# A change to a kernel

A Trainium2 kernel in raw Bass. Each change is traced through the code before it is run; then its result is given, and at the end why.

## The inputs

From the reference program:

~~~python
D_MODEL = 1024
BATCH = 1
SEQ = 128
DEPTH = 2
DEC_BATCH = 1
DEC_SEQ = 256
PAST_LEN = 128
GRID_W = 64
RW_HEADS = 4
RW_N = 64
RW_W = RW_HEADS * RW_N
RW_LORA_W = 64
RW_LORA_A = 64
RW_LORA_G = 128
RW_DIR = RW_LORA_W + RW_LORA_A + RW_LORA_G
RW_IN = 3 * RW_W + 2 * RW_DIR
RW_GN_EPS = 64e-5
GLA_HEADS = 4
GLA_DK = 32
GLA_DV = 64
GLA_QK = GLA_HEADS * GLA_DK
GLA_W = GLA_HEADS * GLA_DV
GLA_LORA = 16
GLA_DIR = GLA_LORA + GLA_W
GLA_IN = 2 * GLA_QK + GLA_W + 2 * GLA_DIR
GLA_TAU = 16.0
GLA_CHUNK = 64
DIFF_HEADS = 4
DIFF_D = 64
DIFF_W = DIFF_HEADS * 2 * DIFF_D
DIFF_IN = 3 * DIFF_W
Q_BLOCK = 128
ROPE_BASE = 10000.0
MIX_W = RW_W + GLA_W + DIFF_W
IN_W = RW_IN + GLA_IN + DIFF_IN
D_FF = 2816
N_MOD = 9
LN_EPS = 1e-5
NORM_EPS = 1e-6
ALPHA = (2 * DEPTH) ** 0.25
BETA = (8 * DEPTH) ** -0.25
F32 = jnp.float32
kernel_name = 'hybrid_rwkv7_gla_diffattn_dit_step'
~~~

The reference program's inputs, by name, type and shape:

~~~text
x_prompt: float32 [1, 128, 1024]
x_sample: float32 [1, 256, 1024]
state_rwkv: float32 [1, 2, 2, 4, 64, 64]
state_gla: float32 [1, 2, 2, 4, 32, 64]
cache_diff_k: float32 [1, 2, 128, 4, 128]
cache_diff_v: float32 [1, 2, 128, 4, 128]
c: float32 [1, 1024]
c_ctx: float32 [1024]
w_ada: float32 [2, 1024, 9216]
b_ada: float32 [2, 9216]
ln_g: float32 [2, 3, 1024]
ln_b: float32 [2, 3, 1024]
ffn_w_gate: float32 [2, 2, 1024, 2816]
ffn_w_up: float32 [2, 2, 1024, 2816]
ffn_w_down: float32 [2, 2, 2816, 1024]
w_in: float32 [2, 1024, 3872]
w_out: float32 [2, 1024, 1024]
rw_mu: float32 [2, 2, 1280]
rw_k_k: float32 [2, 256]
rw_k_a: float32 [2, 256]
rw_w0: float32 [2, 2, 256]
rw_w_up: float32 [2, 2, 64, 256]
rw_a0: float32 [2, 2, 256]
rw_a_up: float32 [2, 2, 64, 256]
rw_g_up: float32 [2, 2, 128, 256]
rw_r_k: float32 [2, 2, 4, 64]
rw_gn_g: float32 [2, 2, 256]
rw_gn_b: float32 [2, 2, 256]
gla_a_up: float32 [2, 2, 16, 128]
gla_a_b: float32 [2, 2, 128]
gla_gn_g: float32 [2, 64]
diff_lam: float32 [2, 4, 64]
diff_gn_g: float32 [2, 128]
~~~

## The kernel

This version passes the check below. Parts that the changes do not touch are left out, as marked.

~~~python
import math
from contextlib import ExitStack
import numpy as np
import concourse.bass as bass
from concourse import mybir
F32 = mybir.dt.float32
I32 = mybir.dt.int32
FR = mybir.dt.float32r
ALU = mybir.AluOpType
ACT = mybir.ActivationFunctionType
AX = mybir.AxisListType.X
P = 128
# ... lines 13 to 15 left out
GROUPS = 3
TOK = GROUPS * P
# ... lines 18 to 23 left out
RW_W = 256
# ... lines 25 to 28 left out
GLA_DK = 32
GLA_LORA = 16
GLA_TAU = 16.0
# ... lines 32 to 36 left out
LN_EPS = 1e-5
NORM_EPS = 1e-6
RW_GN_EPS = 64e-5
DECAY = -math.exp(-0.5)
CHUNK = 64
WPAD = TOK + 3
WIN = slice(1, WPAD - 1)
GLA_HALVES = (64, 32, 16)
GLA_BASE = 16
GLA_CLAMP = 80.0
# ... lines 47 to 61 left out
def pcol(g):
    return 1 + P * g + (g > 0)
# ... lines 64 to 111 left out
        one = s // (2 * h) == t // (2 * h)
# ... lines 113 to 115 left out
    one = s // GLA_BASE == t // GLA_BASE
# ... lines 117 to 135 left out
class Line:
    def __init__(self, eng, sem):
        self.eng, self.sem, self.n = eng, sem, 0
    def step(self, ins):
        ins.then_inc(self.sem, 1)
        self.n += 1
    def settle(self):
        self.eng.wait_ge(self.sem, self.n)
    def link(self, ins):
        self.step(ins)
        self.settle()
# ... lines 147 to 157 left out
def trunk_kernel(nc, x_in, c_in, consts, weights, w_ad, par_in, ln_in, row_in, bgate_in, rw_state_in, gla_state_in,
                 kc_in, vc_in, y_out, rw_out, gla_out, k_out, v_out, dumps=None):
    with ExitStack() as ctx:
        def sb(name, shape):
            return ctx.enter_context(nc.sbuf_tensor(name, shape, F32))
        every = []
        def sem(name, lasting=False):
            s = ctx.enter_context(nc.semaphore(name))
            if not lasting:
                every.append(s)
            return s
        ps = [ctx.enter_context(nc.psum_tensor(f"bank{i}", [P, 512], F32)) for i in range(8)]
# ... lines 170 to 190 left out
        def con(name):
            return const[:, CONST[name]]
        ident = con("ident")
# ... lines 194 to 227 left out
        psh = put(10 * WPAD).rearrange("p (i t) -> p i t", i=10)
# ... lines 229 to 238 left out
        praw = put(10 * WPAD).rearrange("p (i t) -> p i t", i=10)
# ... lines 240 to 255 left out
        gz = put(2 * TOK).rearrange("p (d t) -> p d t", d=2)
        ge = put(2 * TOK).rearrange("p (d t) -> p d t", d=2)
# ... lines 258 to 272 left out
        kr = put(2 * 2 * 2 * WPAD).rearrange("p (d i s t) -> p d i s t", d=2, i=2, s=2)
        be = put(2 * 2 * WPAD).rearrange("p (d i t) -> p d i t", d=2, i=2)
        kh = put(2 * 2 * WPAD).rearrange("p (d i t) -> p d i t", d=2, i=2)
        vt = put(GROUPS * RW_W).rearrange("p (g n) -> p g n", g=GROUPS)
# ... lines 277 to 280 left out
        def wide():
            return put(2 * WPAD).rearrange("p (i t) -> p i t", i=2)
        pp, kk, kn, rkd = wide(), wide(), wide(), wide()
        put.at = 0
        sw, sa, cs = wide(), wide(), wide()
# ... lines 286 to 292 left out
        put.at = ffn_mark + 2 * WPAD
# ... lines 294 to 296 left out
        assert put.at <= ffn_mark + 10 * WPAD
# ... lines 298 to 309 left out
        assert put.at <= ffn_mark + 10 * WPAD
# ... lines 311 to 319 left out
        att_max = small[:, 20:24].rearrange("p (b c) -> p b c", b=2)
        att_r = small[:, 24:28].rearrange("p (b c) -> p b c", b=2)
        att_sum = small[:, 28:52].rearrange("p (u c) -> p u c", c=2)
        diff_ss = small[:, 52:64]
        gla_ss = small[:, 64:88]
        gn_mean = small[:, 88:112]
        gn_var = small[:, 112:136]
        bonus = small[:, 136:160]
        diff_gn = lnrow[:, 1, 0:P]
        eps_col = sb("eps_col", [P, 1])
        arrived = [sem(f"arrived{s}") for s in range(RING)]
        used = sem("used")
        x_loaded = sem("x_loaded", True)
        y_stored = sem("y_stored", True)
        par_loaded = sem("par_loaded", True)
        lnrow_loaded = sem("lnrow_loaded", True)
        gate_bias_loaded = sem("gate_bias_loaded", True)
        meeting = sem("meeting")
# ... lines 338 to 407 left out
        rw_loaded = sem("rw_loaded", True)
        gla_silu = sem("gla_silu")
        gla_var = sem("gla_var")
        gla_std = sem("gla_std")
        squares = sem("squares")
# ... lines 413 to 418 stand in the diff
        lora_mm = sem("lora_mm")
        rates_ready = sem("rates_ready")
        cum_ready = sem("cum_ready")
        decay_exp = sem("decay_exp")
        decay_used = sem("decay_used")
# ... lines 424 to 478 left out
        with nc.Block() as block:
            @block.scalar
            def _(sc):
                sc.dma_start(silu_c[:, :, :], c_in).then_inc(x_loaded, 16)
                sc.dma_start(const[:, :], consts).then_inc(x_loaded, 16)
                sc.dma_start(x[:, :, :], x_in).then_inc(x_loaded, 16)
                sc.wait_ge(x_loaded, 16 * FIRST_DMAS)
                sc.activation(silu_c[:, :, :], silu_c[:, :, :], ACT.Silu)
            @block.vector
            def _(ve):
                ve.memset(eps_col[:, :], LN_EPS)
        with nc.Fori(0, DEPTH) as l:
            with nc.Block() as block:
                @block.sync
                def _(sp):
                    rounds = N_CHUNKS // RING
                    def load(n, slot):
                        sp.dma_start(ring[:, slot, :], weights[l, n]).then_inc(arrived[slot], 16)
                    for s in range(RING):
# ... lines 498 to 506 left out
                def _(pe):
                    def chunk(n, turn=0):
                        pe.wait_ge(arrived[n % RING], 16 * (n // RING + 1) + 16 * turn)
                    def modulation(j):
# ... lines 511 to 524 left out
                        for i in range(16):
                            if i % 4 == 0:
                                pe.wait_ge(mod_row_ready, 4 * j + i // 4 + 1)
                            mm = pe.matmul(ps[6][:, 2 * i:2 * i + 2], mod_row[0:2, i * P:i * P + P], ident[0:2, 0:2],
# ... lines 529 to 537 left out
                    def turn_x(j):
                        for k in range(KT):
# ... lines 540 to 542 left out
                            for g in range(GROUPS):
                                if k == 0 and j > 0:
                                    pe.wait_ge(x_ready, GROUPS * (j - 1) + g + 1)
                                mm = pe.transpose(bank[:, g * P:g * P + P], x[:, g, k * P:k * P + P], ident)
# ... lines 547 to 653 left out
                    def attention():
                        for u in range(8):
                            src = (qd if u < 4 else kd)[:, u % 4, P:TOK]
                            pe.matmul(ps[u][:, 0:LAT], con("rope_rot"), src, start=True, stop=True).then_inc(rope_mm, 1)
# ... lines 658 to 671 left out
                        def turn(u):
# ... lines 673 to 675 left out
                            for b in range(1 if u < HEADS else 3):
                                mm = pe.transpose(ps[6][:, b * P:b * P + P], att[:, u % 2, b * P:b * P + P], ident)
# ... lines 678 to 695 left out
                    def gla():
# ... lines 697 to 712 left out
                        for d in range(2):
                            for g in range(GROUPS):
                                mm = pe.transpose(ps[6 + d][:, g * P:g * P + P], g_kl[:, d, g * P:g * P + P], ident)
                            mm.then_inc(gla_keys_mm, 1)
                        pe.wait_ge(gla_keysT, 2)
                        for i in range(GROUPS):
                            for d in range(2):
# ... lines 720 to 733 left out
                                                   skip_group_check=True)
                                mm.then_inc(gla_out_mm, 1)
                                if i < 2:
                                    if i == 1:
                                        pe.wait_ge(gla_state, d + 1)
# ... lines 739 to 756 stand in the diff
                                    mm = pe.matmul(ps[4 * d + 2 * i + part][:, 0:WPAD - 2],
                                                   rw_up[lo:lo + 64, d, i * P:i * P + P],
                                                   psh[lo:lo + 64, 8 + d, WIN], start=True, stop=True)
                            mm.then_inc(lora_mm, 1)
                        for d in range(2):
                            pe.wait_ge(bonus_in, d + 1)
                            for g in range(GROUPS):
                                for i in range(2):
                                    mm = pe.matmul(ps[4 * d][:, 4 * g:4 * g + 4], rkd[:, i, pcol(g):pcol(g) + P],
                                                   r_k[:, d, i, :], start=(i == 0), stop=(i == 1))
                            mm.then_inc(bonus_mm, 1)
                    def rwkv_units():
                        for i in range(GROUPS):
                            for d in range(2):
                                t = slice(pcol(ORDER[d][i]), pcol(ORDER[d][i]) + P)
# ... lines 772 to 780 left out
                            for d in range(2):
                                t = slice(pcol(ORDER[d][i]), pcol(ORDER[d][i]) + P)
# ... lines 783 to 787 left out
                                for hp in range(2):
                                    pe.transpose(ps[4 * d + 3][:, hp * P:hp * P + P], be[:, d, hp, t], ident)
                                    mm = pe.transpose(ps[4 * d + 3][:, 256 + hp * P:256 + hp * P + P], kh[:, d, hp, t], ident)
# ... lines 791 to 809 left out
                            for d in range(2):
                                g = ORDER[d][i]
                                pe.wait_ge(inv_ready, 2 * (RW_LEVELS * i + RW_LEVELS - 1) + d + 1)
                                for h in range(HEADS):
                                    v = vt[:, g, 64 * h:64 * h + 64]
# ... lines 815 to 818 left out
                            for s in range(2):
                                for d in range(2):
                                    lo = 64 * (s if d == 0 else 1 - s)
                                    t = slice(pcol(ORDER[d][i]) + lo, pcol(ORDER[d][i]) + lo + 64)
# ... lines 823 to 914 left out
                def _(sc):
                    own = Line(sc, line_s)
                    def round_unit(stretch, u, place, turn=0, du=0):
# ... lines 918 to 920 left out
                        sc.activation(place, unit_of(FIRST[stretch], u), ACT.Copy).then_inc(w_rounded, 1)
                    def modulation(j):
                        for b in range(4):
                            sc.wait_ge(mod_row_mm, 6 * j + b + 1)
                            sc.activation(mod_row[0:2, b * 512:b * 512 + 512], ps[b][0:2, :],
                                          ACT.Copy).then_inc(mod_row_ready, 1)
                    def gates(j):
                        for c in range(2):
                            for n in range(2):
                                sc.wait_ge(gate_wide, 4 * j + 2 * c + n + 1)
                                sc.activation(gate[:, c, n * 512:n * 512 + 512], ps[4 + 2 * c + n][:, :], ACT.Copy,
                                              scale=1.0 if j == 1 else 0.5).then_inc(gate_ready, 1)
                    def turn_x(j):
# ... lines 934 to 938 left out
                        for k in range(1, KT, 2):
                            sc.wait_ge(turned, KT * j + k + 1)
                            sc.activation(full[:, k, 0:P], ps[1][:, 0:P], ACT.Identity, bias=cond[:, k, 0:1],
                                          scale=cond[:, 8 + k, 0:1])
                            sc.activation(full[:, k, P:TOK], ps[1][:, P:TOK], ACT.Identity, bias=cond[:, k, 1:2],
                                          scale=cond[:, 8 + k, 1:2]).then_inc(turn_odd, 1)
                        for k in range(KT):
# ... lines 946 to 949 left out
                            sc.activation(h_hi[:, k, :], full[:, k, :], ACT.Copy).then_inc(h_rounded, 1)
# ... lines 951 to 969 left out
                    def norm(j):
                        sc.wait_ge(stats_ready, j + 1)
                        sc.activation(ln_r[:, :, 0], ln_mv[:, :, 1], ACT.Sqrt, bias=eps_col[:, 0:1]).then_inc(std_ready, 1)
                        sc.wait_ge(rstd_ready, j + 1)
                        for g in range(GROUPS):
                            sc.activation(x[:, g, :], x[:, g, :], ACT.Identity, bias=ln_r[:, g, 2:3],
                                          scale=ln_r[:, g, 1:2]).then_inc(normed, 1)
                    def project():
# ... lines 978 to 993 left out
                        sc.activation(adT[0:64, :], ps[0][0:64, 0:TOK], ACT.Copy).then_inc(feat_out, 1)
                        for i in range(2 * N_FEAT):
# ... lines 996 to 1001 left out
                            if i < 10:
                                sc.activation(praw[:, i, 1:1 + P], bank[:, 0:P], ACT.Copy)
                                out = praw[:, i, pcol(1):pcol(1) + LAT]
                                src, scale = bank[:, P:TOK], 1.0
                            elif i < 12:
                                out, src, scale = (qg, bank[:, 0:TOK], GLA_DK ** -0.5) if i == 10 else (kg, bank[:, 0:TOK], 1.0)
                            elif i < 20:
                                out, src, scale = (qd if i < 16 else kd)[:, i % 4, :], bank[:, 0:TOK], 1.0
                            sc.activation(out, src, ACT.Copy, scale=scale).then_inc(feat_out, 1)
                        for u in range(GROUPS * N_TOKM):
# ... lines 1012 to 1019 left out
                            sc.activation(out, ps[(2 if q % 2 else 5) + g][:, 0:256], ACT.Copy).then_inc(tokm_out, 1)
                    def attention():
# ... lines 1022 to 1024 left out
                        sc.activation(lam4[:, 2:4], lam4[:, 0:2], ACT.Exp).then_inc(lam_exp, 1)
                        def exponents(u):
# ... lines 1027 to 1030 left out
                            for c in range(2):
                                ins = sc.activation(e_sb[:, u % 2, c, 0:n], ps[2 * (u % 3) + c][:, 0:n], ACT.Exp,
                                                    bias=att_max[:, u % 2, c:c + 1], scale=DIFF_D ** -0.5,
                                                    accum_out=att_sum[:, u, c:c + 1])
                            ins.then_inc(exp_done, 1)
                        def weights_out(u):
# ... lines 1037 to 1040 left out
                            sc.activation(attT[:, u % 2, 0:n], ps[6][:, 0:n], ACT.Copy).then_inc(weightsT_ready, 1)
                        def outputs(u):
# ... lines 1043 to 1046 left out
                            sc.activation(mixed[:, g, 512 + h * P:512 + h * P + P], ps[7][:, 0:P],
                                          ACT.Copy).then_inc(att_out, 1)
# ... lines 1049 to 1052 left out
                                weights_out(i - 2)
                            if i >= 3:
                                outputs(i - 3)
                        sc.wait_ge(att_var, 1)
                        sc.activation(diff_ss, diff_ss, ACT.Sqrt).then_inc(att_std, 1)
                        sc.wait_ge(stored, 32)
# ... lines 1059 to 1068 stand in the diff
                            sc.wait_ge(gla_dist, u + 1)
                            if u % GLA_LEVELS < GLA_LEVELS - 1:
                                own.link(sc.activation(g_exp[:, b, 0, :], g_dist[:, b, :], ACT.Abs))
                                sc.activation(g_exp[:, b, 0, :], g_exp[:, b, 0, :], ACT.Exp,
                                              scale=-1.0 / GLA_TAU).then_inc(gla_exp, 1)
                            else:
                                sc.activation(g_exp[:, b, 0, :], g_dist[:, b, :], ACT.Exp, scale=1.0 / GLA_TAU)
                                sc.activation(g_exp[:, b, 1, :], g_dist[:, b, :], ACT.Exp,
                                              scale=-1.0 / GLA_TAU).then_inc(gla_exp, 1)
                        for d in range(2):
                            sc.wait_ge(gla_last, d + 1)
                            sc.activation(g_e0[:, d, :], gb[:, d, :], ACT.Exp, scale=1.0 / GLA_TAU)
                            sc.activation(g_kl[:, d, :], g_kl[:, d, :], ACT.Exp, scale=1.0 / GLA_TAU).then_inc(gla_last_exp, 1)
                        for d in range(2):
                            sc.wait_ge(gla_keys_mm, d + 1)
                            sc.activation(g_klt[:, d, :], ps[6 + d][:, 0:TOK], ACT.Copy).then_inc(gla_keysT, 1)
                        for i in range(GROUPS):
                            for d in range(2):
                                sc.wait_ge(gla_out_mm, 2 * i + d + 1)
                                sc.activation(g_o[:, d, ORDER[d][i], :], ps[2 * (i % 2) + d][:, 0:GLA_W],
                                              ACT.Copy).then_inc(gla_out_read, 1)
                        sc.activation(gd[:, :, :, :], gd[:, :, :, :], ACT.Silu).then_inc(gla_silu, 1)
                        sc.wait_ge(gla_state, 2)
                        sc.dma_start(gla_out[l], g_st[:, :, 0, :]).then_inc(stored, 16)
                        sc.wait_ge(gla_var, 1)
                        sc.activation(gla_ss, gla_ss, ACT.Sqrt).then_inc(gla_std, 1)
# ... lines 1095 to 1112 stand in the diff
                                ins = sc.activation(sa[:, i, WIN], ps[4 * d + 2 * i + 1][:, 0:WPAD - 2], ACT.Sigmoid,
                                                    bias=a0[:, d, i:i + 1])
                            ins.then_inc(rates_ready, 1)
                            sc.wait_ge(cum_ready, d + 1)
                            sc.activation(pp[:, :, WIN], cs[:, :, WIN], ACT.Exp, scale=DECAY)
                            own.link(sc.activation(sw[:, :, WIN], sw[:, :, WIN], ACT.Exp, scale=DECAY))
                            sc.activation(cs[:, :, WIN], cs[:, :, WIN], ACT.Exp, scale=-DECAY).then_inc(decay_exp, 1)
                    def rwkv_units():
                        for i in range(GROUPS):
                            for d in range(2):
                                sc.wait_ge(raw_mm, 2 * i + d + 1)
                                sc.activation(bk[:, d, :], ps[4 * d + 3][:, :], ACT.Copy).then_inc(bk_ready, 1)
                            for v in range(1, RW_LEVELS):
                                for d in range(2):
                                    sc.wait_ge(lx_mm, 2 * ((RW_LEVELS - 1) * i + v - 1) + d + 1)
                                    sc.activation(wsb[:, d, :, :], ps[4 * d][:, :], ACT.Copy).then_inc(lx_ready, 1)
                    def rwkv_gates():
                        sc.dma_start(rw_out[l], st[:, :, 0, :]).then_inc(stored, 16)
                        for d in range(2):
                            for g in range(GROUPS):
                                sc.wait_ge(gates_mm, GROUPS * d + g + 1)
                                ins = sc.activation(ggate[:, d, g, :], ps[1 + 3 * d + g][:, 0:256], ACT.Copy)
                        ins.then_inc(gates_out, 1)
                        sc.wait_ge(rw_var, 1)
                        sc.activation(gn_var, gn_var, ACT.Sqrt).then_inc(rw_std, 1)
                        sc.wait_ge(stored, 64)
                    def mix_out():
                        for m in range(2):
                            round_unit("out", m, out_w_hi[:, m, :])
                        for k in range(1, KT, 2):
                            sc.wait_ge(mix_turned, k + 1)
                            sc.activation(mixT[:, k, :], ps[1][:, 0:TOK], ACT.Copy).then_inc(mix_odd, 1)
                        for k in range(KT):
# ... lines 1146 to 1149 left out
                            sc.activation(mixT_hi[:, k, :], mixT[:, k, :], ACT.Copy).then_inc(mix_rounded, 1)
# ... lines 1151 to 1180 left out
                def _(ve):
# ... lines 1182 to 1186 left out
                    def modulation(j):
                        ve.wait_ge(gate_bias_loaded, 16 * NMIX * l + 16 * (j + 1))
                        for n in range(2):
                            ve.wait_ge(mod_row_mm, 6 * j + 5 + n)
                            ins = ve.tensor_tensor(gate_row[:, n * 512:n * 512 + 512], ps[4 + n][0:2, :],
                                                   gate_row[:, n * 512:n * 512 + 512], ALU.add)
                        ins.then_inc(gate_row_ready, 1)
                        ve.wait_ge(mods_done, j + 1)
                        own.link(ve.tensor_tensor(cond[:, :, :], ps[6][:, 0:32].rearrange("p (i c) -> p i c", c=2),
                                                  b_mod[:, j, :].unsqueeze(2).to_broadcast([P, 16, 2]), ALU.add))
# ... lines 1197 to 1234 left out
                    def norm(j):
                        ve.wait_ge(acc_done, j + 1)
                        for g in range(GROUPS):
                            for n in range(2):
                                ins = ve.tensor_tensor(res_tmp[:, g, n * 512:n * 512 + 512], ps[2 + 2 * g + n][:, :],
                                                       gate[:, min(g, 1), n * 512:n * 512 + 512], ALU.mult)
                        ins.then_inc(acc_read, 1)
# ... lines 1242 to 1249 left out
                        for g in range(GROUPS):
                            ins = ve.bn_aggr(ln_mv[:, g, :], ln_stat[:, g, :])
                        ins.then_inc(stats_ready, 1)
# ... lines 1253 to 1330 left out
                    def gla():
                        own.step(ve.memset(g_att[:, :, :, :], 0.0))
                        for d in range(2):
                            ve.wait_ge(gla_log_abs, d + 1)
                            own.link(ve.scalar_tensor_tensor(gz[:, d, :], gz[:, d, :], 0.0, ge[:, d, :], ALU.min, ALU.subtract))
                            a, b, keep = gb[:, d, :], gz[:, d, :], gla_keep[:, d, :]
# ... lines 1337 to 1339 left out
                        def distance(u):
# ... lines 1341 to 1347 left out
                            ins = ve.tensor_tensor(out, b, b[:, :, at:at + 1].to_broadcast([P, TOK // width, width]),
                                                   ALU.subtract)
                            if v == GLA_LEVELS - 1:
                                own.link(ins)
                                ins = ve.tensor_scalar(g_dist[:, u % 2, :], g_dist[:, u % 2, :], -GLA_CLAMP * GLA_TAU,
                                                       GLA_CLAMP * GLA_TAU, ALU.max, ALU.min)
                            ins.then_inc(gla_dist, 1)
                        def scale(u):
# ... lines 1356 to 1362 left out
                        def read(u):
                            d, v = u // GLA_LEVELS, u % GLA_LEVELS
                            mask = gla_base[:, d, :] if v == GLA_LEVELS - 1 else halves[:, 1 - d, GLA_HALVES[v].bit_length() - 1, :]
                            mask = mask.bitcast(I32).unsqueeze(1).to_broadcast([P, GROUPS, P])
                            ve.wait_ge(gla_att_mm, u + 1)
                            for h in range(HEADS):
                                own.step(ve.copy_predicated(g_att[:, d, h, :].rearrange("p (g t) -> p g t", g=GROUPS), mask,
                                                            ps[4 * (u % 2) + h][:, 0:TOK].rearrange("p (g t) -> p g t", g=GROUPS)))
                            own.settle()
# ... lines 1372 to 1374 left out
                        for u in range(n + 1):
                            if u + 1 < n:
                                distance(u + 1)
                            if u < n:
                                scale(u)
                            if u >= 1:
                                read(u - 1)
                        for d in range(2):
                            b = gb[:, d, :].rearrange("p (g t) -> p g t", g=GROUPS)
                            last = b[:, :, P - 1:P] if d == 0 else b[:, :, 0:1]
                            ve.tensor_tensor(g_kl[:, d, :].rearrange("p (g t) -> p g t", g=GROUPS),
                                             last.to_broadcast([P, GROUPS, P]), b, ALU.subtract).then_inc(gla_last, 1)
# ... lines 1387 to 1390 left out
                        for i in range(2):
                            for d in range(2):
                                ve.wait_ge(gla_state_mm, 2 * i + d + 1)
                                if i == 0:
                                    ve.tensor_tensor(g_st[:, d, 0, :], ps[4 + d][:, 0:GLA_W], con("gla_blk"),
                                                     ALU.mult).then_inc(gla_state, 1)
                                else:
                                    end = P * ORDER[d][i] + (P - 1 if d == 0 else 0)
                                    own.link(ve.tensor_tensor(g_sq[:, d, 0, :], ps[4 + d][:, 0:GLA_W], con("gla_blk"), ALU.mult))
# ... lines 1400 to 1410 left out
                        own.link(ve.reciprocal(gla_ss, gla_ss))
                        own.link(ve.tensor_tensor(o, o, gla_ss.unsqueeze(2).to_broadcast(heads), ALU.mult))
                        own.link(ve.tensor_tensor(o, o, row("gla_g").unsqueeze(1).to_broadcast(heads), ALU.mult))
                        ve.wait_ge(gla_silu, 1)
                        own.link(ve.tensor_tensor(g_o[:, :, :, :], g_o[:, :, :, :], gd[:, :, :, :], ALU.mult))
                        own.step(ve.tensor_tensor(mixed[:, :, 256:512], g_o[:, 0, :, :], g_o[:, 1, :, :], ALU.add))
                    def rwkv():
                        own.step(ve.memset(st[:, :, 0, :], 0.0))
                        own.step(ve.tensor_scalar(ka1, prm("k_a"), -1.0, 1.0, ALU.mult, ALU.add))
                        for i in range(2):
                            own.step(ve.tensor_scalar(kn[:, i, WIN], psh[:, 4 + i, WIN], prm("k_k")[:, i:i + 1], None, ALU.mult))
                        own.settle()
# ... lines 1423 to 1433 stand in the diff
                            for i in range(2):
                                a, b, keep = cs[:, i, WIN], sw[:, i, WIN], rw_keep[:, d, WIN]
                                if d == 1:
                                    a, b, keep = a[:, ::-1], b[:, ::-1], keep[:, ::-1]
                                own.step(ve.tensor_tensor_scan(a, keep, b, 0.0, ALU.mult, ALU.add))
                            own.settle()
                            ve.tensor_tensor(sw[:, :, WIN], cs[:, :, WIN], sw[:, :, WIN], ALU.subtract).then_inc(cum_ready, 1)
                            for i in range(2):
                                own.step(ve.tensor_scalar(kn[:, i, WIN], sa[:, i, WIN], prm("k_a")[:, i:i + 1], ka1[:, i:i + 1],
                                                          ALU.mult, ALU.add))
# ... lines 1444 to 1449 stand in the diff
                            own.step(ve.tensor_tensor(kh[:, d, :, WIN], kn[:, :, WIN], cs[:, :, WIN], ALU.mult))
                            own.step(ve.tensor_tensor(be[:, d, :, WIN], sa[:, :, WIN], cs[:, :, WIN], ALU.mult))
                            own.step(ve.tensor_tensor(kr[:, d, :, 0, WIN], kk[:, :, WIN], sw[:, :, WIN], ALU.mult))
                            own.step(ve.tensor_tensor(kr[:, d, :, 1, WIN], r_, pp[:, :, WIN], ALU.mult))
                            for g in range(GROUPS):
                                first = pcol(g) + (CHUNK - 1 if d == 0 else 0)
                                own.step(ve.tensor_copy(pend[:, d, :, 2 * g:2 * g + 2], pp[:, :, first:first + CHUNK + 1:CHUNK]))
                            own.settle()
                            ve.wait_ge(bonus_mm, d + 1)
                            own.link(ve.tensor_copy(bonus[:, 12 * d:12 * d + 12], ps[4 * d][:, 0:12]))
                            ve.sem_inc(decay_used, 1)
                    def rwkv_units():
                        for i in range(GROUPS):
                            for d in range(2):
                                ve.wait_ge(prod_mm, 2 * i + d + 1)
                                mask = rw_mask[:, d, :].unsqueeze(1).to_broadcast([P, 2, 256])
                                for h in range(HEADS):
                                    own.step(ve.tensor_tensor(m4[:, d, h, :].rearrange("p (s n) -> p s n", s=2),
                                                              ps[4 * d + h][:, :].rearrange("p (s n) -> p s n", s=2), mask,
                                                              ALU.mult))
                                own.settle()
                                ve.sem_inc(prod_ready, 1)
                            for d in range(2):
                                ve.wait_ge(raw_mm, 2 * i + d + 1)
                                for h in range(2):
                                    own.step(ve.tensor_copy(am[:, d, h::2, :], ps[4 * d + h][:, 0:256].rearrange(
                                        "p (h n) -> p h n", h=2)))
                                own.settle()
                                wide = [P, HEADS, P]
                                m0 = halves[:, d, 0, :].unsqueeze(1).to_broadcast(wide)
                                m0t = halves[:, 1 - d, 0, :].unsqueeze(1).to_broadcast(wide)
                                one = ident.unsqueeze(1).to_broadcast(wide)
                                own.step(ve.tensor_tensor(xz[:, 0, d, :, :], m4[:, d, :, 0:P], m0t, ALU.mult))
                                own.step(ve.tensor_tensor(xz[:, 1, d, :, :], am[:, d, :, :], m0, ALU.mult))
                                own.settle()
                                own.step(ve.tensor_tensor(xz[:, 0, d, :, :], one, xz[:, 0, d, :, :], ALU.subtract))
                                ve.tensor_tensor(xz[:, 1, d, :, :], one, xz[:, 1, d, :, :], ALU.subtract).then_inc(inv_ready, 1)
                            for v in range(1, RW_LEVELS):
                                for d in range(2):
# ... lines 1489 to 1491 left out
                                    for s in range(n):
                                        ins = ve.tensor_tensor(xz[:, s, d, :, :], xz[:, s, d, :, :],
                                                               ps[4 * d + 1 + s][:, :].rearrange("p (h n) -> p h n", h=HEADS),
                                                               ALU.subtract)
                                    ins.then_inc(inv_ready, 1)
                            for s in range(2):
# ... lines 1498 to 1506 left out
                                for d in range(2):
# ... lines 1508 to 1511 left out
                                    blk = con("ones_blk").unsqueeze(1).to_broadcast([P, 2, P])
# ... lines 1513 to 1516 left out
                                    for hp in range(2):
                                        own.step(ve.tensor_scalar(state[:, hp * P:hp * P + P], stmp[:, d, hp * P:hp * P + P],
                                                                  pend[:, d, hp, 2 * g + c:2 * g + c + 1], None, ALU.mult))
                                    own.settle()
# ... lines 1521 to 1523 left out
                    def rwkv_gates():
# ... lines 1525 to 1529 left out
                        own.link(ve.tensor_tensor(y, y, gn_mean.unsqueeze(2).to_broadcast(heads), ALU.subtract))
# ... lines 1531 to 1533 left out
                        for d in range(2):
                            own.step(ve.tensor_tensor(
                                gtmp2[:, d, :, :].rearrange("p g (h n) -> p (g h) n", h=HEADS),
                                vt[:, :, :].rearrange("p g (h n) -> p (g h) n", h=HEADS),
                                bonus[:, 12 * d:12 * d + 12].unsqueeze(2).to_broadcast([P, 12, 64]), ALU.mult))
                        ve.wait_ge(rw_std, 1)
                        own.link(ve.reciprocal(gn_var, gn_var))
                        own.link(ve.tensor_tensor(y, y, gn_var.unsqueeze(2).to_broadcast(heads), ALU.mult))
                        for d in range(2):
                            wide = [P, GROUPS, 256]
                            gain = row("gn_g")[:, 256 * d:256 * d + 256].unsqueeze(1).to_broadcast(wide)
                            shift = row("gn_b")[:, 256 * d:256 * d + 256].unsqueeze(1).to_broadcast(wide)
# ... lines 1546 to 1550 left out
                        own.step(ve.tensor_tensor(mixed[:, :, 0:256], yall[:, 0, :, :], yall[:, 1, :, :], ALU.add))
# ... lines 1552 to 1590 left out
                def _(po):
                    def norm(j):
                        for g in range(GROUPS):
                            po.wait_ge(scaled, GROUPS * j + g + 1)
                            po.tensor_tensor(x[:, g, :], x[:, g, :], lnrow[:, 1, :], ALU.add).then_inc(x_ready, 1)
                        if j < NMIX - 1:
                            po.dma_start(gate_row[:, :], bgate_in[l, :, j + 1, :]).then_inc(gate_bias_loaded, 16)
                        if j == 1:
                            po.wait_ge(x_ready, GROUPS * (j + 1))
                            po.dma_start(lnrow[:, :, :], ln_in[l, j + 1].partition_broadcast(P)).then_inc(lnrow_loaded, 16)
                    def rwkv_units():
                        for i in range(GROUPS):
                            for v in range(1, RW_LEVELS):
                                for d in range(2):
                                    if v == 1:
                                        po.wait_ge(inv_ready, 2 * RW_LEVELS * i + d + 1)
                                    else:
                                        po.wait_ge(lx_mm, 2 * ((RW_LEVELS - 1) * i + v - 2) + d + 1)
                                    po.tensor_tensor(off[:, d, :, :], am[:, d, :, :],
                                                     halves[:, d, v, :].unsqueeze(1).to_broadcast([P, HEADS, P]),
                                                     ALU.mult).then_inc(off_ready, 1)
                    po.dma_start(par[:, :], par_in[l]).then_inc(par_loaded, 16)
                    po.dma_start(wad[:, :, :], w_ad[l]).then_inc(par_loaded, 16)
                    po.dma_start(rows[:, :], row_in[l].partition_broadcast(P)).then_inc(par_loaded, 16)
                    po.dma_start(gate_row[:, :], bgate_in[l, :, 0, :]).then_inc(gate_bias_loaded, 16)
                    po.dma_start(kc, kc_in[l]).then_inc(par_loaded, 16)
                    po.dma_start(vc, vc_in[l]).then_inc(par_loaded, 16)
                    po.dma_start(lnrow[:, :, :], ln_in[l, 0].partition_broadcast(P)).then_inc(lnrow_loaded, 16)
                    meet = Meeting(po)
                    norm(0)
                    meet()
                    meet()
# ... lines 1623 to 1628 stand in the diff
                    po.dma_start(lnrow[:, :, :], ln_in[l, 1].partition_broadcast(P)).then_inc(lnrow_loaded, 16)
                    meet()
                    norm(1)
                    norm(2)
            for q in every:
                nc.gpsimd.sem_clear(q)
# ... lines 1635 to 1640 left out
def kernel(**inputs):
# ... lines 1642 to 1716 left out
    cc = np.stack([a["c_ctx"], a["c"][0]], 1).reshape(KT, P, 2).transpose(1, 0, 2)
    ins = {"x_in": xx, "c_in": cc, "consts": shape_constants(), "weights": weights, "w_ad": ad, "par_in": par,
# ... lines 1719 to 1738 left out
~~~

## The check

Each version is built for the chip and then run in the instruction-level simulator with its race detector on. The run must end, and the outputs must be finite and agree with the reference within bounds. A version can fail by a data race, a semaphore race, a deadlock, NaN or inf, wrong values, a read of memory that it has not written, or a refusal by the build. The simulator fills memory that was never written with NaN and refuses most reads of bytes that still belong to an earlier tile.

## Change 1, to the kernel above

~~~diff
--- before.py
+++ after.py
@@ -413,6 +413,7 @@
         norm_mm = sem("norm_mm")
         norm_sq = sem("norm_sq")
         norm_root = sem("norm_root")
+        kk_ready = sem("kk_ready")
         values_mm = sem("values_mm")
         values_out = sem("values_out")
         lora_in = sem("lora_in")
@@ -739,18 +740,20 @@
                                     pe.matmul(ps[4 + d][:, 0:GLA_W], g_klt[:, d, t], vg[:, g, :], start=True,
                                               stop=True).then_inc(gla_state_mm, 1)
                     def rwkv():
+                        for g in range(GROUPS):
+                            for i in range(2):
+                                mm = pe.transpose(ps[6 + g // 2][:, g % 2 * 256 + i * P:g % 2 * 256 + i * P + P],
+                                                  psh[:, 6 + i, pcol(g):pcol(g) + P], ident)
+                        mm.then_inc(values_mm, 1)
                         pe.wait_ge(squares, 1)
                         for i in range(2):
-                            mm = pe.matmul(ps[i][:, 0:WPAD - 2], con("ones_blk"), kk[:, i, WIN], start=True, stop=True)
+                            mm = pe.matmul(ps[4 + i][:, 0:WPAD - 2], con("ones_blk"), kk[:, i, WIN], start=True, stop=True)
                         mm.then_inc(norm_mm, 1)
-                        for g in range(GROUPS):
-                            for i in range(2):
-                                mm = pe.transpose(ps[2 + g][:, i * P:i * P + P], psh[:, 6 + i, pcol(g):pcol(g) + P], ident)
-                        mm.then_inc(values_mm, 1)
-                        pe.wait_ge(norm_sq, 1)
-                        pe.wait_ge(values_out, 1)
-                        pe.wait_ge(lora_in, 1)
-                        for d in range(2):
+                        for d in range(2):
+                            pe.wait_ge(lora_in, d + 1)
+                            if d == 1:
+                                pe.wait_ge(norm_sq, 1)
+                                pe.wait_ge(values_out, 1)
                             for i in range(2):
                                 for part in range(2):
                                     lo = 64 * part
@@ -1059,10 +1062,12 @@
                     def gla():
                         for d in range(2):
                             sc.wait_ge(gla_log_mm, d + 1)
-                            own.link(sc.activation(gz[:, d, :], ps[6 + d][:, 0:TOK], ACT.Identity,
+                            own.step(sc.activation(gz[:, d, :], ps[6 + d][:, 0:TOK], ACT.Identity,
                                                    bias=prm("gla_b")[:, d:d + 1]))
-                            own.link(sc.activation(ge[:, d, :], gz[:, d, :], ACT.Abs))
-                            own.link(sc.activation(ge[:, d, :], ge[:, d, :], ACT.Exp, scale=-1.0))
+                        own.settle()
+                        own.link(sc.activation(ge[:, :, :], gz[:, :, :], ACT.Abs))
+                        own.link(sc.activation(ge[:, :, :], ge[:, :, :], ACT.Exp, scale=-1.0))
+                        for d in range(2):
                             sc.activation(ge[:, d, :], ge[:, d, :], ACT.Ln, bias=1.0).then_inc(gla_log_abs, 1)
                         for u in range(2 * GLA_LEVELS):
                             b = u % 2
@@ -1095,18 +1100,17 @@
                         sc.wait_ge(stored, 48)
                     def rwkv():
                         for d in range(2):
-                            sc.activation(psh[0:64, 8 + d, WIN], psh[0:64, 8 + d, WIN], ACT.Tanh)
-                            ins = sc.activation(psh[:, d, WIN], psh[:, d, WIN], ACT.Sigmoid)
-                        ins.then_inc(lora_in, 1)
+                            sc.activation(psh[0:64, 8 + d, WIN], psh[0:64, 8 + d, WIN], ACT.Tanh).then_inc(lora_in, 1)
+                        for d in range(2):
+                            sc.activation(psh[:, d, WIN], psh[:, d, WIN], ACT.Sigmoid)
                         sc.wait_ge(values_mm, 1)
                         for g in range(GROUPS):
-                            ins = sc.activation(vt[:, g, :], ps[2 + g][:, 0:256], ACT.Copy)
+                            ins = sc.activation(vt[:, g, :], ps[6 + g // 2][:, g % 2 * 256:g % 2 * 256 + 256], ACT.Copy)
                         ins.then_inc(values_out, 1)
-                        sc.wait_ge(norm_sq, 1)
-                        sc.activation(sw[:, :, WIN], sw[:, :, WIN], ACT.Sqrt).then_inc(norm_root, 1)
                         for d in range(2):
                             sc.wait_ge(lora_mm, d + 1)
-                            sc.wait_ge(decay_used, d + 1)
+                            if d == 1:
+                                sc.wait_ge(decay_used, 1)
                             for i in range(2):
                                 sc.activation(sw[:, i, WIN], ps[4 * d + 2 * i][:, 0:WPAD - 2], ACT.Sigmoid,
                                               bias=w0[:, d, i:i + 1])
@@ -1423,11 +1427,8 @@
                         ve.tensor_tensor(kk[:, :, WIN], kn[:, :, WIN], kn[:, :, WIN], ALU.mult).then_inc(squares, 1)
                         ve.wait_ge(norm_mm, 1)
                         for i in range(2):
-                            ins = ve.tensor_scalar(sw[:, i, WIN], ps[i][:, 0:WPAD - 2], 1e-24, None, ALU.max)
+                            ins = ve.tensor_scalar(pp[:, i, WIN], ps[4 + i][:, 0:WPAD - 2], 1e-24, None, ALU.max)
                         ins.then_inc(norm_sq, 1)
-                        ve.wait_ge(norm_root, 1)
-                        own.link(ve.reciprocal(sw[:, :, WIN], sw[:, :, WIN]))
-                        ve.tensor_tensor(kk[:, :, WIN], kn[:, :, WIN], sw[:, :, WIN], ALU.mult).then_inc(decay_used, 1)
                         k_, r_ = psh[:, 4:6, WIN], psh[:, 2:4, WIN]
                         for d in range(2):
                             ve.wait_ge(rates_ready, d + 1)
@@ -1444,6 +1445,7 @@
                             own.settle()
                             own.link(ve.tensor_tensor(kn[:, :, WIN], kn[:, :, WIN], k_, ALU.mult))
                             ve.tensor_tensor(rkd[:, :, WIN], r_, kn[:, :, WIN], ALU.mult).then_inc(bonus_in, 1)
+                            ve.wait_ge(kk_ready, 1)
                             own.step(ve.tensor_tensor(sa[:, :, WIN], sa[:, :, WIN], kk[:, :, WIN], ALU.mult))
                             own.settle()
                             ve.wait_ge(decay_exp, d + 1)
@@ -1623,6 +1625,10 @@
                     po.dma_start(g_st[:, :, 1, :], gla_state_in[l]).then_inc(gla_loaded, 16)
                     meet()
                     po.dma_start(st[:, :, 1, :], rw_state_in[l]).then_inc(rw_loaded, 16)
+                    po.wait_ge(norm_sq, 1)
+                    po.tensor_scalar(pp[:, :, WIN], pp[:, :, WIN], -0.5, None, ALU.pow).then_inc(norm_root, 1)
+                    po.wait_ge(norm_root, 1)
+                    po.tensor_tensor(kk[:, :, WIN], kn[:, :, WIN], pp[:, :, WIN], ALU.mult).then_inc(kk_ready, 1)
                     meet()
                     rwkv_units()
                     meet()
~~~

### Trace

1. The hunks, in order.
   - Hunk 1 adds the semaphore `kk_ready`, through `sem(...)`, so it joins `every`.
   - Hunk 2 (PE, `rwkv`) issues the value transposes first, into banks 6 and 7. The norm products move from banks 0, 1 to 4, 5. The lora products of d=0 wait only for `lora_in` 1. Those of d=1 wait for `lora_in` 2, `norm_sq` 1 and `values_out` 1.
   - Hunk 3 (ACT, `gla`) merges Abs and Exp over both halves of `gz`/`ge`.
   - Hunk 4 (ACT, `rwkv`) increments `lora_in` per Tanh, moves the Sigmoids after them, reads `vt` from banks 6, 7, drops the Sqrt with its `norm_sq` wait, and waits `decay_used` 1 only for d=1.
   - Hunk 5 (DVE) writes the clamped norm into `pp` instead of `sw`, and drops the wait on `norm_root`, the reciprocal, the product into `kk` and its `decay_used` increment.
   - Hunk 6 (DVE) adds `ve.wait_ge(kk_ready, 1)` after the `rkd` product.
   - Hunk 7 (Pool) adds a `pow` in place on `pp`, then `kk = kn * pp`, which increments `kk_ready`.

2. Semaphore `kk_ready`: one increment per layer by Pool, one wait by DVE that both d=0 and d=1 pass with value 1. It is in `every`, and `nc.gpsimd.sem_clear(q)` clears it at the end of the layer as it does the others. `norm_root` now has one increment (Pool `pow`) and one wait (Pool itself). The removed wait on it, in DVE, leaves no consumer without a producer in the printed lines.

3. PE banks for the transposes: g=0 gives bank 6 columns 0:128 and 128:256. g=1 gives `g % 2 * 256` = 256, bank 6 columns 256:512. g=2 gives bank 7 columns 0:256. ACT reads `ps[6 + g // 2][:, g % 2 * 256 : +256]`: bank 6 0:256, bank 6 256:512, bank 7 0:256. These match, each lies inside 512 fp32 columns, and ACT reads after `values_mm` 1, with all six transposes completed in order on PE.

4. Can the norm products in banks 4, 5 collide with anything? PE writes 385 columns (`WPAD - 2` = 387 - 2), inside a bank. DVE reads them after `norm_mm` 1 and increments `norm_sq`. The lora products of d=0 go to `ps[2*i + part]`, banks 0 to 3, which nothing else in this stage holds before them. Those of d=1 go to banks 4 to 7. They need the DVE read finished (`norm_sq` 1) and the ACT read finished (`values_out` 1), and both waits stand before them. The bank side closes.

5. `lora_in`: ACT gives 1 after Tanh of `psh[0:64, 8, WIN]` and 2 after Tanh of slot 9. PE reads `psh[lo:lo + 64, 8 + d, WIN]` after d+1. The rows 64:128 are not changed by Tanh. The Sigmoids of `psh[:, 0:2]` no longer feed `lora_in`. Their consumers, the gate products, come in a later stage. `values_out` is raised by a later ACT instruction, and the ACT queue is strict FIFO. A `meet()` also stands between the stages. No fault is shown here.

6. `decay_used`: DVE's `ve.sem_inc(decay_used, 1)` after each d now gives 1 and 2. ACT at d=1 waits for 1, which is the end of d=0 on DVE. Old counts were 1 (kk), 2, 3 with waits 1, 2; the new count is shifted by one and consistent. At d=0 ACT writes `sw` without a wait, and no earlier DVE instruction of this stage touches `sw` any longer. This closes.

7. GLA: the two Identity steps write `gz[:, 0]` and `gz[:, 1]`; `own.settle()` waits for both. Abs and Exp follow through `own.link`. Ln d=0 raises `gla_log_abs` 1, and DVE then overwrites `gz[:, 0, :]`. The merged Abs read all of `gz` before that, and it was settled. DVE reads `ge[:, 0]` while ACT's Ln writes `ge[:, 1]`, which is disjoint. This closes.

8. Pool operands: `pp`, `kk`, `kn` are SBUF tensors, so the rule that Pool cannot reach PSUM is kept. `pp` is written by DVE before `norm_sq`, and Pool waits for it. Between `pow` and the product Pool waits on `norm_root`. That is the wait the Trainium skill's GPSIMD Engine Reference asks for where cores differ, and it is enough here. The value is at least 1e-24, so power -0.5 is at most 1e12 and finite. Whether Pool takes `ALU.pow` in `tensor_scalar` the Trainium skill does not say.

9. Who else writes `kn` while Pool reads it? Pool's read is `po.tensor_tensor(kk[:, :, WIN], kn[:, :, WIN], pp[:, :, WIN], ALU.mult).then_inc(kk_ready, 1)`. DVE's next write is in d=0: `own.step(ve.tensor_scalar(kn[:, i, WIN], sa[:, i, WIN], prm("k_a")...` followed by `kn = kn * k_`. DVE's order in d=0 is: wait `rates_ready` 1, two scans on `cs`, `cum_ready` 1, write `kn` for i=0 and 1, settle, multiply `kn`, write `rkd`, and only then `ve.wait_ge(kk_ready, 1)`. The wait comes after both writes.

10. Does `rates_ready` 1 imply Pool's read by another path? ACT raises it after reading banks 0 to 3, behind `lora_mm` 1. ACT also passed `values_mm` before. `lora_mm` 1 follows `lora_in` 1 on PE. At d=0 PE waits neither for `norm_sq` nor for anything of Pool. DVE itself has raised `norm_sq`, which starts Pool but does not wait for its end. No edge leads from Pool's product to DVE's `kn` write. Formerly DVE itself read `kn` for `kk` before this write, and that product raised `decay_used` 1, for which ACT waited before it raised `rates_ready` 1, so the move to Pool opened this gap. The read and the write touch the same bytes with nothing between them.

11. The same question for `pp`. ACT at d=0 does `sc.wait_ge(cum_ready, d + 1)` and then `sc.activation(pp[:, :, WIN], cs[:, :, WIN], ACT.Exp, scale=DECAY)`. `cum_ready` 1 comes from DVE before its `kk_ready` wait. So ACT's write of `pp` is unordered with Pool's `pow`, which reads and writes `pp`, and with Pool's product, which reads it. That is a second unordered pair, a write against a write as well as against reads.

12. `kk`: Pool writes it after `norm_sq`, and PE read the squares in `kk` before `norm_mm` 1, which DVE waited for. DVE reads `kk` after `kk_ready`. This one is ordered. At d=1 the `kn` and `pp` writes come behind `decay_used` 1 and DVE's d=0 pass of `kk_ready`, so only d=0 is exposed.

13. No cycle appears: Pool needs `norm_sq`, which needs `norm_mm`, which needs `squares`, none of which needs Pool's results.

14. Weighing: the unordered `kn` and `pp` accesses at d=0 exist on every schedule, since no semaphore path orders them. Wrong values could follow if Pool is late, but the race detector should speak first. A refusal of `pow` on Pool remains a small unknown. The forecast is a data race on `pp` or `kn` between Pool and ACT or DVE.

Verdict before the run: it fails with a data race (chance of passing: 4 in 100).

### Result

The version was refused by the build.

~~~text
AssertionError: tensor_scalar on nc.gpsimd: op0=pow and op1=bypass must each be one of bypass, add, subtract, mult, max, min, is_equal, is_gt, is_ge, is_le, is_lt, the Pool engine's TENSOR_SCALAR op set (neuron-cc: NCC_IXCG966 "Instruction engine check failed (Pool)"; a bit-vector op pair is a Vector-engine-only form there, NCC_IBIR766). not_equal and the bit-vector ops run on nc.vector.tensor_scalar; divide, pow, mod and abs_max on neither engine's tensor_scalar
  line 1733, in kernel: trunk_kernel(nc, *args)
  line 1592, in trunk_kernel: @block.gpsimd
  line 1629, in _: po.tensor_scalar(pp[:, :, WIN], pp[:, :, WIN], -0.5, None, ALU.pow).then_inc(norm_root, 1)
~~~

## Trying a fix

The build refuses `po.tensor_scalar(pp[:, :, WIN], pp[:, :, WIN], -0.5, None, ALU.pow)`, line 1629: op0 is pow, op1 the bypass standing for None, and pow is outside Pool's set. The message denies it to the Vector engine's `tensor_scalar` too, so moving the line cannot help. Hunk 7 brought it in. The repair can supply 1/sqrt by the earlier pair: ACT `Sqrt`, then DVE `reciprocal`, on `pp`, leaving the product on Pool. A second `norm_sq` count can mark the reciprocal. Behind the refusal lie the unordered pairs of steps 9 to 11: at d=0 DVE rewrites `kn`, and ACT rewrites `pp` after `cum_ready` 1, while Pool may still read both. One `kk_ready` wait before the instruction that raises `cum_ready` covers both.

~~~diff
--- before.py
+++ after.py
@@ -1108,4 +1108,6 @@
                             ins = sc.activation(vt[:, g, :], ps[6 + g // 2][:, g % 2 * 256:g % 2 * 256 + 256], ACT.Copy)
                         ins.then_inc(values_out, 1)
+                        sc.wait_ge(norm_sq, 1)
+                        sc.activation(pp[:, :, WIN], pp[:, :, WIN], ACT.Sqrt).then_inc(norm_root, 1)
                         for d in range(2):
                             sc.wait_ge(lora_mm, d + 1)
@@ -1430,4 +1432,6 @@
                             ins = ve.tensor_scalar(pp[:, i, WIN], ps[4 + i][:, 0:WPAD - 2], 1e-24, None, ALU.max)
                         ins.then_inc(norm_sq, 1)
+                        ve.wait_ge(norm_root, 1)
+                        ve.reciprocal(pp[:, :, WIN], pp[:, :, WIN]).then_inc(norm_sq, 1)
                         k_, r_ = psh[:, 4:6, WIN], psh[:, 2:4, WIN]
                         for d in range(2):
@@ -1439,4 +1443,5 @@
                                 own.step(ve.tensor_tensor_scan(a, keep, b, 0.0, ALU.mult, ALU.add))
                             own.settle()
+                            ve.wait_ge(kk_ready, 1)
                             ve.tensor_tensor(sw[:, :, WIN], cs[:, :, WIN], sw[:, :, WIN], ALU.subtract).then_inc(cum_ready, 1)
                             for i in range(2):
@@ -1446,5 +1451,4 @@
                             own.link(ve.tensor_tensor(kn[:, :, WIN], kn[:, :, WIN], k_, ALU.mult))
                             ve.tensor_tensor(rkd[:, :, WIN], r_, kn[:, :, WIN], ALU.mult).then_inc(bonus_in, 1)
-                            ve.wait_ge(kk_ready, 1)
                             own.step(ve.tensor_tensor(sa[:, :, WIN], sa[:, :, WIN], kk[:, :, WIN], ALU.mult))
                             own.settle()
@@ -1626,7 +1630,5 @@
                     meet()
                     po.dma_start(st[:, :, 1, :], rw_state_in[l]).then_inc(rw_loaded, 16)
-                    po.wait_ge(norm_sq, 1)
-                    po.tensor_scalar(pp[:, :, WIN], pp[:, :, WIN], -0.5, None, ALU.pow).then_inc(norm_root, 1)
-                    po.wait_ge(norm_root, 1)
+                    po.wait_ge(norm_sq, 2)
                     po.tensor_tensor(kk[:, :, WIN], kn[:, :, WIN], pp[:, :, WIN], ALU.mult).then_inc(kk_ready, 1)
                     meet()
~~~

No `pow` remains, and the formula is the earlier one. The chain is `norm_sq` 1, `norm_root` 1, `norm_sq` 2, `kk_ready` 1, without a cycle. The second `norm_sq` count follows the first through ACT, so PE's wait for 1 is safe. DVE's earlier `kk_ready` wait precedes its `kn` writes and, through `cum_ready`, ACT's `pp` write. What remains is a hidden fault in the moved banks or in storage that `sw` or `pp` shares in left-out lines. Chance of passing: 85 in 100.

The patched version passed the check.

The pass confirms the `Sqrt` and `reciprocal` pair and the moved wait together, not hunk by hunk; it was not run on a chip. The patch cures the fault and keeps the product on Pool. It gives up part of the change: ACT again waits for `norm_sq` and takes the root, and DVE inverts it. At d=0 `cum_ready` now also waits for Pool. Separate `kk_ready` waits before the `kn` writes and before ACT's Exp into `pp` would order less.

## Why change 1 failed

The deciding rule comes from the builder's message: an ALU op has to be in the set that the engine accepts for that instruction form. The refusal comes while `trunk_kernel` is being traced, before any race detector can run. Before the change ACT's `Sqrt` and DVE's `reciprocal` took the inverse root, so no such op was needed.

The race of steps 9 to 11 was read from the code and never run. Its rule is that accesses on these engines (Pool, DVE, ACT) are ordered only by waits and explicit drains, and by what is built on them, such as a barrier; before the change DVE read and wrote `kn` itself, with the waits on `decay_used` 1 (ACT) and `rates_ready` 1 (DVE) between the two.

On a chip. The build refuses this version, so no program exists and nothing reaches a chip.

The trace in hindsight. Step 8 stopped short. It checked the memory of the new Pool operands and the size of the result, but left the op itself open. Step 14 went wrong: it called the refusal "a small unknown" and ranked the race first, although a refusal by the build comes before any detector.

The changed line itself shows the op and the engine. The removed code is a warning as well: it used two instructions on two engines for the inverse root, and no printed Pool compute line before this change uses an op other than `ALU.add` or `ALU.mult`. The deciding list is the one that the builder's message prints, and the message ties it to an engine check of neuron-cc.

Steps 9 to 11 hold by the printed waits. No semaphore path leads from Pool's product to DVE's `kn` write or to ACT's `pp` write at d=0. The patched version puts DVE's wait on `kk_ready` ahead of the instruction that raises `cum_ready`, which orders both writes.

To carry over. When a change moves arithmetic to another engine or brings in a new ALU op, check each op against the set that the builder accepts for that engine and that exact instruction form: here `pow` is refused in `tensor_scalar` on Pool, and the message denies it to the Vector engine's `tensor_scalar` too. An op whose legality stays open should weigh heavily in the forecast, because a build refusal comes ahead of every fault found in simulation.
